# A change to a kernel

A Trainium2 kernel in raw Bass. Each change is traced through the code before it is run; then its result is given, and at the end why.

## The inputs

From the reference program:

~~~python
D_MODEL = 1024
BATCH = 1
SEQ = 256
DEPTH = 2
GRID_W = 64
CTX_LEN = 256
HEAD_DIM = 64
MIX_WIDTH = D_MODEL
N_MIX_HEADS = MIX_WIDTH // HEAD_DIM
N_DIR = 2
RET_HEADS = N_MIX_HEADS // 4
RET_WIDTH = RET_HEADS * HEAD_DIM
RET_CHUNK = 128
GDN_HEADS = N_MIX_HEADS // 4
GDN_WIDTH = GDN_HEADS * HEAD_DIM
GDN_CHUNK = 64
GDN_CONV = 5
SWA_HEADS = N_MIX_HEADS - RET_HEADS - GDN_HEADS
SWA_KV_HEADS = SWA_HEADS // 4
SWA_GROUP = SWA_HEADS // SWA_KV_HEADS
SWA_WIDTH = SWA_HEADS * HEAD_DIM
SWA_KV_WIDTH = SWA_KV_HEADS * HEAD_DIM
WINDOW = 128
ATTN_BLOCK = 128
ROPE_BASE = 10000.0
RET_COLS = 4 * RET_WIDTH
GDN_COLS = 4 * GDN_WIDTH + 2 * N_DIR * GDN_HEADS
SWA_COLS = SWA_WIDTH + 2 * SWA_KV_WIDTH
IN_COLS = RET_COLS + GDN_COLS + SWA_COLS
DENSE_FF = 2816
N_EXPERTS = 8
TOP_K = 2
EXPERT_FF = 3584
MOE_BLOCK = 128
N_DENSE_LAYERS = (DEPTH + 1) // 2
N_MOE_LAYERS = DEPTH // 2
EPS = 1e-6
kernel_name = 'hybrid_retention_deltanet_swa_moe_dit'
~~~

The reference program's inputs, by name, type and shape:

~~~text
x: float32 [1, 256, 1024]
c: float32 [1, 1024]
ctx: float32 [1, 256, 1024]
c_ctx: float32 [1024]
ada_w: float32 [2, 1024, 6144]
ada_b: float32 [2, 6144]
norm1_g: float32 [2, 1024]
w_in: float32 [2, 1024, 2832]
ret_decay: float32 [2, 2, 4]
ret_gn_g: float32 [2, 256]
gdn_conv_w: float32 [2, 5, 768]
gdn_a_log: float32 [2, 2, 4]
gdn_dt_bias: float32 [2, 2, 4]
gdn_norm_g: float32 [2, 64]
swa_sink: float32 [2, 8]
w_out: float32 [2, 1024, 1024]
norm2_g: float32 [2, 1024]
ffn_w1: float32 [1, 1024, 2816]
ffn_w3: float32 [1, 1024, 2816]
ffn_w2: float32 [1, 2816, 1024]
router_w: float32 [1, 1024, 8]
moe_w1: float32 [1, 8, 1024, 3584]
moe_w3: float32 [1, 8, 1024, 3584]
moe_w2: float32 [1, 8, 3584, 1024]
final_g: float32 [1024]
~~~

## The kernel

This version passes the check below. Parts that the changes do not touch are left out, as marked.

~~~python
from contextlib import ExitStack
import numpy as np
import concourse.bass as bass
from concourse import mybir
F32 = mybir.dt.float32
I32 = mybir.dt.int32
ALU = mybir.AluOpType
ACT = mybir.ActivationFunctionType
AX_X = mybir.AxisListType.X
P = 128
D = 1024
DT = D // P
CTX = 256
LAT = 256
TOK = CTX + LAT
# ... lines 16 to 22 left out
EXPERTS = 8
EFF = 3584
EC = EFF // 512
GROUP = 32
GROUPS = (3, 2, 4, 3, 3, 3, 3, 1)
BY_COUNT = (5, 0, 2, 3, 4, 1, 6)
SPILL = 4
WHOLE = (0, 1, 2, 3)
PLAN = ((0, WHOLE), (1, WHOLE), (2, WHOLE), (7, (0, 1)), (3, WHOLE), (4, WHOLE), (5, WHOLE), (7, (2, 3)), (6, WHOLE))
STATIC = len(PLAN)
ITEMS = EXPERTS + SPILL
WC = 1024
WCHUNKS = 4
NEG = -1e30
SLOT = 4096
COND = 38
NSLOT = 7
HALVES = 2 * NSLOT
UNITS = 8
LAG = 3
# ... lines 43 to 49 stand in the diff
    CONST[_name] = (_at, _n)
    _at += _n
NCONST = _at
NEARLY = CONST["centre"][0]
FF_PARTS = ((0, 12), (12, 22))
def steps(d):
    return [(t, c) for t in (0, 1, 2, 3) for c in (0, 1)] if d == 0 else \
        [(t, c) for t in (1, 0, 3, 2) for c in (1, 0)]
V_ADAB, V_N1, V_N2, V_CONV, V_RETG, V_FIN, V_GDNG, V_C, V_CC, NVEC = 0, 48, 56, 64, 94, 96, 104, 105, 113, 121
def const_table():
    t = np.zeros((P, NCONST), np.float32)
    def put(name, a):
        o, n = CONST[name]
        t[:, o:o + n] = np.asarray(a, np.float32).reshape(P, n)
    r = np.arange(P)
    row, col = r[:, None], r[None, :]
    same = row // CHUNK == col // CHUNK
    put("ident", np.eye(P))
    put("ones", np.ones((P, P)))
    put("centre", np.eye(P) - (row // HD == col // HD) / HD)
    put("head2", (row // HD == np.arange(2)[None, :]) / HD)
    put("incl0", same & (row <= col))
    put("incl1", same & (row >= col))
    put("half0", row < CHUNK)
    put("half1", row >= CHUNK)
    put("same", same)
    def in_chunk(m):
        return m[row, row // CHUNK * CHUNK + np.arange(CHUNK)[None, :]]
    put("neg0", in_chunk(np.where(col >= row, 0.0, NEG)))
    put("neg1", in_chunk(np.where(col <= row, 0.0, NEG)))
    put("eye", in_chunk(np.eye(P)))
    put("before", row < col)
    put("iota", np.broadcast_to(col, (P, P)))
    lv = [(col // b == row // b + 1) & ((col // b) % 2 == 1) for b in LEVELS]
    put("level", np.stack([in_chunk(m | m.T) for m in lv], 1))
    kept = [(col // b == row // b) & np.where(row // b % 2 == 0, row >= col, row <= col) for b in LEVELS[1:]]
    put("keep", np.stack([in_chunk(m) for m in kept], 1))
    put("tri", np.stack([in_chunk(row <= col), in_chunk(row >= col)], 1))
    j = np.arange(256).reshape(2, P).T[:, :, None]
    i = np.arange(256)[None, None, :]
    put("diff", i - j)
    put("diag2", 1.0 + (i == j))
    put("band", np.where(np.abs(i - j) <= 128, 0.0, NEG))
    n = np.arange(LAT, dtype=np.float32)
    inv = np.float32(10000.0) ** (-np.arange(16, dtype=np.float32) / np.float32(16))
    f = r % 32
    ang = np.where(f[:, None] < 16, (n // 64)[None, :], (n % 64)[None, :]).astype(np.float32) * inv[f % 16][:, None]
    put("cos", np.cos(ang))
# ... lines 98 to 103 stand in the diff
    return t
def needed(l):
    return 0 if l == 0 else CTX
class Ledger:
    def __init__(self, nc, ctx, known):
        self.nc, self.ctx, self.known = nc, ctx, known
        self.sems, self.count, self.at = {}, {}, {}
    def sem(self, name):
        if name not in self.sems:
            self.sems[name] = self.ctx.enter_context(self.nc.semaphore(name))
# ... lines 114 to 119 left out
    def when(self, name, key):
        if self.known is None:
# ... lines 122 to 126 left out
    def noted(self, name, key, default):
        return self.at.get((name, key), default) if self.known is None else self.known.at[name, key]
def build(nc, A, out, ctab, known):
    ctx = ExitStack()
    with ctx:
        L = Ledger(nc, ctx, known)
        mark, when = L.mark, L.when
        def sb(name, n, dt=F32):
            return ctx.enter_context(nc.sbuf_tensor(name, [P, n], dt))
        ring = sb("ring", NSLOT * SLOT)
        xT = sb("xT", DT * TOK)[:, :].rearrange("p (k n) -> p k n", k=DT)
        hbuf = sb("hT", DT * TOK)
        hT = hbuf[:, :].rearrange("p (k n) -> p k n", k=DT)
        oT = hT
        table = sb("table", NCONST)
        work = sb("work", 6192)
        gates = sb("gates", 2048)
        tmpA, tmpB = sb("tmpA", 512), sb("tmpB", 512)
        vecT = sb("vecT", 2 * P)
        mods = [sb(f"mods{l}", 96) for l in range(2)]
        cond = sb("cond", DT * COND)
        arow = sb("arow", 512)
        one = sb("one", 1)
        rows = sb("rows", 64)
        small = sb("small", 616)
        ints = sb("ints", 12, I32)
        psum = [ctx.enter_context(nc.psum_tensor(f"bank{i}", [P, 512], F32)) for i in range(8)]
        def const(name, i=None):
            o, n = CONST[name]
            return table[:, o:o + n] if i is None else table[:, o + i * CHUNK:o + (i + 1) * CHUNK]
        ident = const("ident")
        eps = const("eps")
# ... lines 159 to 257 left out
        hrow = work[:, 0:2048].rearrange("p (t n) -> p t n", t=2)
        osb = work[:, 0:2048]
        yrow = work[:, 2048:3072]
        pick = work[:, 3072:3328]
        wpick = work[:, 3328:4352]
        spread = work[:, 4352:5376]
        route = tmpA[:, :]
        router_mod = arow[:, 0:DT * GROUP].rearrange("p (k n) -> p k n", k=DT)
        raw_rows = arow[:, DT * GROUP:DT * GROUP + LAT]
# ... lines 267 to 272 stand in the diff
            sm_at[0] += n
            return small[:, sm_at[0] - n:sm_at[0]]
        ab = sml(64)
        spz, spe, spl = sml(32), sml(32), sml(32)
        gl = sml(32)
        beta = sml(32)
        gex = sml(128)
        gcs = sml(32)
        kdf = sml(32)
# ... lines 282 to 291 left out
        router = sb("router", 64)[:, :].rearrange("p (k e) -> p k e", k=DT)
# ... lines 293 to 303 left out
        itemf = small[:, 352:352 + 6 * (ITEMS + 1)]
        items = itemf.rearrange("p (i u) -> p i u", i=6)
        poolone = sb("poolone", 1)
# ... lines 307 to 332 left out
        for l in range(2):
# ... lines 334 to 350 left out
            if l == 0:
                s = 3
                for f0, f1 in FF_PARTS:
# ... lines 354 to 358 left out
                    for f in range(f0, f1, 4):
                        m = min(4, f1 - f)
                        v = slot(s)[:, 0:m * D].rearrange("p (q n) -> p q n", q=m)
                        load(("down", f), s, [(v, A["ffn_w2"][0][f * P:(f + m) * P, :].rearrange(
                            "(q p) n -> p q n", p=P))])
                        s = 3 + (s - 2) % 4
        phase_done = ctx.enter_context(nc.semaphore("phase_done"))
        AFTER_PHASE = {("up", 0): 2}
        moe_used = ctx.enter_context(nc.semaphore("moe_used"))
# ... lines 368 to 377 stand in the diff
            return c == WCHUNKS - 1
        def half(s):
            return ring[:, s * SLOT // 2:(s + 1) * SLOT // 2]
        def stream(chunks):
            order = []
            for i, c in enumerate(chunks):
                order += [("w13", c, b) for b in range(4)] if joint(c) else \
                    [("w1", c, b) for b in parts(c)] + [("w3", c, b) for b in parts(c)]
# ... lines 386 to 390 left out
        def chunks_of(u):
            return PLAN[u][1] if type(u) is int else WHOLE
        def pieces_before(u):
            return sum(len(stream(c)) for _, c in PLAN[:u]) if type(u) is int else (u - 1) * NPIECE
        def chunks_before(u):
            return sum(len(c) for _, c in PLAN[:u]) if type(u) is int else (u - 1) * 4
        def column(u):
            return PLAN[u][0] if type(u) is int and u < STATIC else u - 1
        def moe_slot(u, n):
            return ((pieces_before(u) if type(u) is int else 0) + n + 4) % HALVES
# ... lines 401 to 404 left out
        def slot_fills(u, n):
            s = moe_slot(u, n)
            if type(u) is int:
# ... lines 408 to 411 left out
            return (u - 1) * each + (landed(fixed, len(fixed) - 1, s) - EXPERTS * each + landed(stream(WHOLE), n, s))
# ... lines 413 to 415 left out
        assert pieces_before(STATIC) == EXPERTS * NPIECE and chunks_before(STATIC) == 4 * EXPERTS
        def width(c):
            return WC // 4 if c < WCHUNKS - 1 else WC // 8
        def both_halves(b, m):
            return psum[b][:, 0:m * 2 * P].rearrange("p (g a n) -> p g a n", a=2, n=P)
        def groups(u):
            return GROUPS[PLAN[u][0]] if type(u) is int and u < STATIC else 4
        block = ctx.enter_context(nc.Block())
        uses = [0] * 8
        was_read = set()
        def open_bank(pe, key, b):
# ... lines 427 to 430 left out
            L.note("turn", key, uses[b])
            return psum[b]
        def filled(key):
            return mark(f"bank_full{L.at['bank', key]}", key)
        def bank(key):
            return psum[L.noted("bank", key, 0)]
# ... lines 437 to 442 left out
        def drained(key):
            return L.sem(f"bank_read{L.noted('bank', key, 0)}"), L.noted("turn", key, 1)
# ... lines 445 to 458 left out
        def _(sp):
            for t in range(TT):
                src = A["ctx"] if t < 2 else A["x"]
                sp.dma_start(xin[:, t * D:(t + 1) * D], src[0, (t % 2) * P:(t % 2 + 1) * P, :])\
                    .then_inc(*mark("x_in", t, 16))
            held = {}
            for key, s, pieces in loads:
                if key == ("sq", 0):
                    sp.dma_start(table[:, NEARLY:NCONST], ctab[:, NEARLY:NCONST])\
# ... lines 468 to 480 left out
            def expert(u, e):
                w1e = w1[bass.ds(e, 1)].rearrange("o (k p) n -> p (o k) n", p=P)
                w3e = w3[bass.ds(e, 1)].rearrange("o (k p) n -> p (o k) n", p=P)
                w2e = w2[bass.ds(e, 1)].rearrange("o (k p) n -> p (o k) n", p=P)
                for n, (kind, c, b) in enumerate(stream(chunks_of(u))):
                    s = moe_slot(u, n)
                    if type(u) is int and u == 0 and n < HALVES:
# ... lines 488 to 507 left out
            for u in range(STATIC):
                if u == 1:
                    sp.wait_ge(ints_ready, 1)
                i = column(u)
                expert(u, sp.value_load(ints[0:1, i:i + 1], min_val=0, max_val=EXPERTS - 1) if u else 0)
            n_over = sp.value_load(ints[0:1, 0:1], min_val=0, max_val=SPILL)
            with sp.Fori(0, SPILL) as o:
                with sp.If(o < n_over):
                    e = sp.value_load(ints[0:1, bass.ds(o + EXPERTS, 1)], min_val=0, max_val=EXPERTS - 1)
                    expert(o + STATIC, e)
            for t in range(2):
                for q in range(2):
                    sp.wait_ge(*drained(("out", t, q)))
                sp.dma_start(out[0, t * P:(t + 1) * P, :], osb[:, t * D:(t + 1) * D]).then_inc(out_stored, 16)
            sp.wait_ge(out_stored, 32)
        @block.tensor
        def _(pe):
# ... lines 525 to 530 left out
            def mm(o, w, x, start=True, stop=True):
                return nc.tensor.matmul(o, w, x, start=start, stop=stop)
            def turn(o, x, n=P):
                return nc.tensor.transpose(o, x, ident[0:n, 0:n])
            def turn_vectors(l):
                pe.wait_ge(*when(f"vec_in{l}", l))
                o = product(("vec", l))
                turn(o[:, 0:NVEC], vrows[0:NVEC, l * P:(l + 1) * P], NVEC).then_inc(*filled(("vec", l)))
            ada_at = [0]
            def ada(count):
                for _ in range(count):
# ... lines 542 to 549 left out
                    for c in range(4):
                        k = 4 * half + c
                        ins = mm(psum[5][32 * c:32 * c + 32, :], condv[:, k, 6 - 2 * j:38 - 2 * j],
# ... lines 553 to 560 left out
            def ada_turn(l, g):
                pe.wait_ge(*drained(("ada", l, g)))
                o = product(("adaT", l, g), range(6))
                for c in range(4):
                    ins = mm(o[:, 8 * c:8 * c + 8], arow[:, c * P:(c + 1) * P], const("fold"))
                ins.then_inc(*filled(("adaT", l, g)))
            def raw_logits():
                pe.wait_ge(*when("router_scaled", 0))
                o = product("raw")
                for half in range(2):
                    for j in range(4):
                        k = 4 * half + j
                        pe.wait_ge(*drained(("wo", 1, k)))
                        ins = mm(o[GROUP * j:GROUP * (j + 1), 0:LAT], router_mod[:, k, :], xT[:, k, CTX:TOK],
                                 half == 0, half == 1)
                ins.then_inc(*filled("raw"))
            def logits():
                pe.wait_ge(*when("router_shift", 0))
                o = product("logits")
                mm(o[:, 16:24], const("ones"), shift_row)
                pe.wait_ge(*drained("raw"))
                for t in range(2):
                    ins = mm(o[:, 8 * t:8 * t + 8], raw_rows[:, t * P:(t + 1) * P], const("fold"))
                ins.then_inc(*filled("logits"))
            def norm(n, lo=0):
# ... lines 586 to 589 left out
                for t in range(lo // P, TT):
                    ins = mm(o[:, t:t + 1], squares(n)[:, 0, t * P:(t + 1) * P], const("ones")[:, 0:1])
# ... lines 592 to 596 left out
                for t in range(lo // P, TT):
                    ins = mm(o[:, t * P:(t + 1) * P], rstd[:, t:t + 1].to_broadcast([P, P]), ident)
                ins.then_inc(*filled(("rstd", n)))
            def by_channel(key, w, c, x, lo=0, n=None, ks=range(DT), banks=range(8)):
                o = product(key, banks)
                for k in ks:
                    if n is not None:
# ... lines 604 to 641 left out
            def window(l):
# ... lines 643 to 656 left out
                def turn_probs(j):
                    for p in range(2):
                        pe.wait_ge(*when("probs", (l, j, p)))
                        o = product(("pt", l, j, p), range(6))
                        for k in range(2 if pairs[j][1] < 2 else 4):
                            ins = turn(o[:, k * P:(k + 1) * P], prob(2 * j + p, 512)[:, k * P:(k + 1) * P])
                        ins.then_inc(*filled(("pt", l, j, p)))
                def values(j):
# ... lines 665 to 668 left out
                    o = psum[6 + m % 2]
# ... lines 670 to 692 left out
            def gate_sums(l):
# ... lines 694 to 696 left out
                for d in range(2):
                    mm(o[:, 16 * d:16 * d + 16], const(f"incl{d}"), gl[:, 16 * d:16 * d + 16])
                mm(o[:, 32:64], const("same"), gl)
                for j, name in enumerate(("half0", "half1")):
                    ins = mm(o[:, 64 + 32 * j:96 + 32 * j], const(name).to_broadcast([P, P]), gl)
# ... lines 702 to 717 left out
            def retention(l):
# ... lines 719 to 746 left out
                for i in range(2):
# ... lines 748 to 750 left out
                    mm(product(("rmean", l, i), range(6))[:, lo:TOK], const("centre"), oraw2[i][:, lo:TOK])\
# ... lines 752 to 755 left out
            def head_scale(which, l, squared, banks):
                tiles = range(needed(l) // P, TT)
                o = product((which + "var", l), banks)
                for i in range(2):
                    pe.wait_ge(*when("head_square", (which, l, i)))
                    for t in tiles:
                        at = (2 * t + i) * 2
                        ins = mm(o[:, at:at + 2], squared[i][:, t * P:(t + 1) * P], const("head2"))
# ... lines 764 to 767 left out
                for i in range(2):
                    o = product((which + "scale", l, i), banks)
                    for t in tiles:
                        for q in range(2):
                            ins = mm(o[q * HD:(q + 1) * HD, t * P:(t + 1) * P],
                                     hroot[:, t, i, q:q + 1].to_broadcast([P, HD]), ident)
# ... lines 774 to 776 left out
            def delta_prepare(l):
                for c in range(6):
                    pe.wait_ge(*when("conv_silu", (l, c)))
                for t in range(TT):
                    for part, cs in enumerate((range(4), range(4, 6))):
                        key = ("ct", l, t, part)
                        o = product(key)
                        for j, c in enumerate(cs):
                            ins = turn(o[:, j * P:(j + 1) * P], acc2[:, c, t * P:(t + 1) * P])
# ... lines 786 to 788 left out
                for t in range(TT):
# ... lines 790 to 792 left out
                    for j in range(4):
                        ins = turn(o[:, j * P:(j + 1) * P], tok[:, t, j * P:(j + 1) * P])
# ... lines 795 to 797 left out
            def between(l, n, part):
# ... lines 799 to 813 left out
                for k in ks:
                    ins = mm(psum[L.at["bank", key]][:, CTX:TOK], w[:, k, (n % 4) * P:(n % 4 + 1) * P],
# ... lines 816 to 819 left out
            def delta(l):
# ... lines 821 to 824 left out
                for t, d in BOTH:
# ... lines 826 to 828 left out
                    for j in range(4):
                        ins = turn(o[:, j * P:(j + 1) * P], kbuf(d, t)[:, j * P:(j + 1) * P])
# ... lines 831 to 833 left out
                    for h in range(4):
                        at = 16 * d + 4 * t + h
                        for cs in CHUNKS:
                            ins = mm(o[cs, h * CHUNK:(h + 1) * CHUNK], gl[:, at:at + 1].to_broadcast([P, CHUNK]),
                                     const(f"incl{d}")[:, cs])
# ... lines 839 to 872 left out
                for t in range(TT):
                    pe.wait_ge(*when("ST_first", (l, t)))
                    by_chunk(("T0", l, t), ((0, gS(t)[:, 256:512], lambda h: const("eye")),))
# ... lines 876 to 916 left out
                for n in range(8):
# ... lines 918 to 936 left out
                    for d, (t, c) in enumerate(at_step):
# ... lines 938 to 943 left out
                        for i in range(2):
                            at = i * P + c * CHUNK
                            for p in range(2):
                                hp = slice(p * HD, p * HD + HD)
                                ins = mm(psum[6 + d][hp, at:at + CHUNK], states[hp, d, i, :],
# ... lines 949 to 968 left out
                    for i in range(2):
                        for d, (t, c) in enumerate(at_step):
# ... lines 971 to 974 left out
                            for p in range(2):
                                h = 2 * i + p
                                ins = mm(psum[6 + d][p * HD:p * HD + HD, at:at + CHUNK],
# ... lines 978 to 998 left out
            def out_project(l, lo):
                for i in range(2):
                    pe.wait_ge(*when("mixed", (l, i)))
                for n in range(2):
                    pe.wait_ge(*weights(("wo", l, n)))
                    for c in range(4):
                        m = 4 * n + c
                        if l == 0 and m < EARLY:
                            for k in (2, 3):
                                ins = mm(psum[L.at["bank", ("wo", 0, m)]][:, :], kslot(where["wo", 0, 0])[:, k, m * P:(m + 1) * P], oT[:, k, :], False, k == 3)
# ... lines 1009 to 1014 left out
            def ffn():
                for half, (f0, f1) in enumerate(FF_PARTS):
# ... lines 1017 to 1048 left out
                    for f in range(f0, f1, 4):
# ... lines 1050 to 1054 left out
                        w = slot(where["down", f])[:, 0:m * D].rearrange("p (q n) -> p q n", q=m)
                        for d in range(DT):
                            for q in range(m):
                                ins = mm(psum[d][:, :], w[:, q, d * P:(d + 1) * P], hidT(f + q - f0),
# ... lines 1059 to 1076 left out
            for k in range(DT):
                o = product(("x", k))
                for t in range(TT):
                    ins = turn(o[:, t * P:(t + 1) * P], xin[:, t * D + k * P:t * D + (k + 1) * P])
# ... lines 1081 to 1118 left out
            mm(o[:, 0:8], const("before"), sel[:, 0, :])
            mm(o[:, 8:16], const("ones"), sel[:, 0, :], True, False)
            mm(o[:, 8:16], const("before"), sel[:, 1, :], False, True)
            mm(o[:, 16:24], const("ones"), sel[:, 0, :], True, False)
            mm(o[:, 16:24], const("ones"), sel[:, 1, :], False, True).then_inc(*filled(key))
            for q in range(2):
                pe.wait_ge(*when("mod", (3, 4 * q + 3)))
                for t in range(2):
                    key = ("row", t, q)
                    o = product(key)
                    for j in range(4):
                        ins = turn(o[:, j * P:(j + 1) * P], hT[:, 4 * q + j, CTX + t * P:CTX + (t + 1) * P])
# ... lines 1131 to 1133 left out
            for t in range(2):
                for q in range(2):
                    pe.wait_ge(*drained(("row", t, q)))
            def gather(u):
                n = GROUP * groups(u)
                for q in range(2):
                    for j in range(4):
                        for t in range(2):
                            ins = mm(psum[q][:, j * P:j * P + n],
# ... lines 1143 to 1148 stand in the diff
                G = groups(u)
                for g in range(G):
                    for half in range(2):
                        for j in range(4):
                            rows_of = slice(GROUP * j, GROUP * j + GROUP)
                            ins = mm(psum[4 + j][:, half * 256:(half + 1) * 256],
                                     yrow[rows_of, g * 256 + half * P:g * 256 + (half + 1) * P],
                                     spread[rows_of, g * 256:(g + 1) * 256], g == 0 and half == 0, g == G - 1 and half == 1)
                ins.then_inc(moe_scattered, 1)
            def item(u, deferred):
                G = groups(u)
                cs, at0 = chunks_of(u), chunks_before(u)
                first_item = type(u) is int and u == 0
# ... lines 1162 to 1166 left out
                def up(kind, c):
                    bank0 = 0 if kind == "w1" else 2
                    n = width(c)
                    for b in parts(c):
                        nk = DT // len(parts(c))
                        w = piece(kind, c, b).rearrange("p (k n) -> p k n", k=nk)
                        for g in range(G):
                            o = psum[bank0 + g * n // 512]
                            at = g * n % 512
                            for k in range(nk):
                                for j in range(4):
                                    ins = mm(o[GROUP * j:GROUP * (j + 1), at:at + n],
                                             hg[:, nk * b + k, GROUP * g:GROUP * (g + 1)], w[:, k, j * n:(j + 1) * n],
# ... lines 1180 to 1182 left out
                def up_both(c, bs):
                    n = width(c)
                    for b in bs:
                        w = piece("w13", c, b).rearrange("p (k a n) -> p k a n", k=2, a=2)
                        for g in range(G):
                            at = g * 2 * n % 512
                            o = psum[g * 2 * n // 512][:, at:at + 2 * n].rearrange("p (a n) -> p a n", a=2)
                            for k in range(2):
                                for j in range(4):
                                    ins = mm(o[GROUP * j:GROUP * (j + 1)],
                                             hg[:, 2 * b + k, GROUP * g:GROUP * (g + 1)], w[:, k, :, j * n:(j + 1) * n],
# ... lines 1194 to 1202 left out
                def lin_up(i):
                    if i or not first_item:
                        pe.wait_ge(moe_hid_ready, at0 + i)
                    up("w3", cs[i])
                def turn_hidden(i):
                    pe.wait_ge(moe_hid_ready, at0 + (i + 1))
                    if i:
                        pe.wait_ge(moe_hidT_ready, at0 + i)
                    elif not first_item:
                        pe.wait_ge(moe_added, u * 4)
                    if i == len(cs) // 2:
                        pe.wait_ge(moe_spread_ready, u + 1)
                    for x in range(G * width(cs[i]) // P):
                        ins = turn(psum[4 + x // 4][:, x % 4 * P:(x % 4 + 1) * P], hid[:, x * P:(x + 1) * P])
                    ins.then_inc(moe_turned, 1)
# ... lines 1218 to 1223 stand in the diff
                        for q in range(2):
                            j, x = divmod(2 * b + q, per)
                            for g in range(G):
                                at = (g * per + x) * P + j * GROUP
                                for s in range(4):
                                    ins = mm(psum[6 + g // 2][GROUP * s:GROUP * (s + 1), g % 2 * 256:(g % 2 + 1) * 256],
                                             mhT[:, at:at + GROUP], w[:, q, s * 256:(s + 1) * 256],
                                             (i, b, q) == (0, 0, 0) and g % 2 == 0,
                                             (i, b, q) == (len(cs) - 1, parts(c)[-1], 1) and (g % 2 == 1 or g == G - 1))
                        ins.then_inc(moe_used, 1)
                def turn_spread():
                    pe.wait_ge(moe_sel_ready, u + 2)
                    for x in range(2 * G):
                        g, t = divmod(x, 2)
                        ins = turn(psum[4 + x // 4][:, x % 4 * P:(x % 4 + 1) * P],
                                   wpick[:, (t * 4 + g) * P:(t * 4 + g + 1) * P])
                    ins.then_inc(moe_spread, 1)
                n, mid = len(cs), len(cs) // 2
                gate_up(0)
# ... lines 1243 to 1248 stand in the diff
                    if i == mid + 1:
                        turn_spread()
                    if joint(cs[i]):
                        pe.wait_ge(moe_silu_ready, at0 + i)
                        up_both(cs[i], (0, 1))
                        turn_hidden(i - 1)
                        up_both(cs[i], (2, 3))
                        continue
                    gate_up(i)
                    turn_hidden(i - 1)
                    lin_up(i)
                down(n - 2)
                if n == mid + 1:
                    turn_spread()
                turn_hidden(n - 1)
# ... lines 1264 to 1270 stand in the diff
            for u in range(STATIC):
                item(u, u > 0)
            scatter(STATIC - 1)
            pe.wait_ge(ints_ready, 1)
            n_over = pe.value_load(ints[0:1, 0:1], min_val=0, max_val=SPILL)
            with pe.Fori(0, SPILL) as o:
                with pe.If(o < n_over):
                    pe.wait_ge(moe_silu_ready, o * 4 + 4 * EXPERTS)
                    gather(o + STATIC)
                    item(o + STATIC, False)
                    scatter(o + STATIC)
            for q in range(2):
                pe.wait_ge(*when("final_rows", q))
                for t in range(2):
                    key = ("out", t, q)
                    o = open_bank(pe, key, 2 * t + q)
                    for j in range(4):
                        ins = turn(o[:, j * P:(j + 1) * P], xT[:, 4 * q + j, CTX + t * P:CTX + (t + 1) * P])
                    ins.then_inc(*filled(key))
        @block.scalar
        def _(act):
# ... lines 1292 to 1294 left out
            def preload_sqrt():
                step(fn(one[:, 0:1], eps, ACT.Sqrt))
            act.dma_start(table[:, 0:NEARLY], ctab[:, 0:NEARLY]).then_inc(*mark("early_in", 0, 16))
# ... lines 1298 to 1337 left out
            def norm(n, lo=0):
# ... lines 1339 to 1348 left out
                fn(root[:, lo // P:TT], bank(("ss", n))[:, lo // P:TT], ACT.Sqrt, bias=eps, scale=1.0 / D)\
# ... lines 1350 to 1367 left out
            def project(l):
# ... lines 1369 to 1399 left out
                fn(spl, spe, ACT.Ln, bias=table[:, CONST["ones"][0]:CONST["ones"][0] + 1])\
                    .then_inc(*mark("gate_exps", l))
            def decays(l, h):
# ... lines 1403 to 1405 left out
                step(fn(m[:, 0:512], const("diff"), ACT.Exp, scale=lgt[:, h:h + 1], bias=l256[:, h:h + 1]))
                fn(growth(h), const("diff"), ACT.Exp, scale=ln1[:, h:h + 1], bias=l256[:, 4 + h:5 + h])\
# ... lines 1408 to 1464 left out
            def head_root(which, l):
                t0 = needed(l) // P
                act.wait_ge(*full((which + "var", l)))
                fn(hroot[:, t0:TT], bank((which + "var", l))[:, 4 * t0:16].rearrange("p (t i q) -> p t i q", i=2, q=2),
                   ACT.Sqrt, bias=eps).then_inc(*read((which + "var", l)))
            def delta_prepare(l):
# ... lines 1471 to 1478 left out
                fn(ssq, ssq, ACT.Sqrt, bias=eps).then_inc(*mark("qk_root", l))
# ... lines 1480 to 1531 left out
            def phase_leave():
                step(fn(one[:, 0:1], eps, ACT.Copy))
# ... lines 1534 to 1552 left out
                phase_enter(2 * l + 2)
                if l:
                    act.dma_start(final_gain, A["final_g"].rearrange("(a b) -> a b", a=4).partition_broadcast(P))\
                        .then_inc(*mark("gain_in", 0, 16))
                norm(2 * l + 1, needed(l))
                if l == 0:
                    ffn()
            for q in range(2):
                for t in range(2):
# ... lines 1562 to 1567 stand in the diff
                step(fn(wexp[:, t, :], lgts[:, t, :], ACT.Exp, bias=nm1[:, t:t + 1]))
            settle()
            fn(one[:, 0:1], eps, ACT.Copy).then_inc(*mark("route_exp", 0))
            def rows_out(u):
                n = GROUP * groups(u)
                for q in range(2):
                    act.wait_ge(moe_gathered, u * 2 + (q + 1))
                    fn(hg[:, 4 * q:4 * q + 4, 0:n], psum[q][:, :].rearrange("p (k n) -> p k n", k=4)[:, :, 0:n],
                       ACT.Copy).then_inc(moe_rows_ready, 1)
            def item(u):
                G = groups(u)
                def two_banks(dst, b, n, f):
                    for at in range(0, n, 512):
                        ins = fn(dst[:, at:min(n, at + 512)], psum[b + at // 512][:, 0:min(n - at, 512)], f)
                    return ins
                cs, at0 = chunks_of(u), chunks_before(u)
                def silu(i):
                    act.wait_ge(moe_used, done_at(u, "w1", cs[i]))
                    if i or not (type(u) is int and u == 0):
# ... lines 1587 to 1611 left out
                if type(u) is int and u + 1 < STATIC:
                    rows_out(u + 1)
            rows_out(0)
            for u in range(STATIC):
                item(u)
            act.wait_ge(ints_ready, 1)
            n_over = act.value_load(ints[0:1, 0:1], min_val=0, max_val=SPILL)
            with act.Fori(0, SPILL) as o:
                with act.If(o < n_over):
                    rows_out(o + STATIC)
                    item(o + STATIC)
# ... lines 1623 to 1629 left out
            for t in range(2):
                act.wait_ge(*when("mean_square", t))
                fn(final_root[:, t:t + 1], final_root[:, t:t + 1], ACT.Sqrt, bias=eps, scale=1.0 / D)\
                    .then_inc(*mark("final_root", t))
        @block.vector
        def _(dve):
# ... lines 1636 to 1711 left out
            def rope(key, dst, name, mkey, lo=0):
# ... lines 1713 to 1716 left out
                step(v.tensor_tensor(tmpA[:, 0:LAT], b[:, CTX:TOK], const("cos"), ALU.mult))
                for q in range(4):
                    o = slice(32 * q, 32 * q + 32)
                    i = slice(32 * (q ^ 1), 32 * (q ^ 1) + 32)
                    ins = v.tensor_tensor(tmpB[o, 0:LAT], b[i, CTX:TOK], const("sin")[o, :], ALU.mult)
# ... lines 1722 to 1725 left out
                v.tensor_tensor(dst[:, CTX:TOK], tmpA[:, 0:LAT], tmpB[:, 0:LAT], ALU.add).then_inc(*mark(name, mkey))
# ... lines 1727 to 1772 left out
            def decay_args(l, h):
                m = dec(h)
                step(v.tensor_scalar(tmpA[:, :], const("diff"), lsum[:, h:h + 1], 0.0, ALU.mult, ALU.min))
                settle()
                v.scalar_tensor_tensor(out=m[:, 512:1024], in0=const("diff"), scalar=ln1[:, h:h + 1],
                                       in1=tmpA[:, :], op0=ALU.mult, op1=ALU.add)\
                    .then_inc(*mark("decay_args", (l, h)))
            def decay_sums(l, h):
                m = dec(h)
                dve.wait_ge(*when("decays_exp", (l, h)))
                step(v.tensor_tensor(m[:, 512:1024], m[:, 512:1024], const("diag2"), ALU.mult))
                step(v.tensor_tensor(m[:, 0:512], m[:, 0:512], growth(h), ALU.add))
            def window(l):
                pairs = window_pairs(l)
                def scored(j):
# ... lines 1788 to 1790 left out
                    for p in range(2):
# ... lines 1792 to 1794 left out
                        if t >= 2:
                            far = slice(640 - 128 * t, 768 - 128 * t)
                            step(v.tensor_tensor(b[:, far], b[:, far],
                                                 const("band")[:, 128:256] if t == 2 else const("band")[:, 256:384],
# ... lines 1799 to 1910 left out
            def delta(l):
# ... lines 1912 to 1951 left out
                for t in range(TT):
                    dve.wait_ge(*when("MT", (l, 0, t)))
                    v.tensor_tensor(gS(t)[:, 256:512].rearrange("p (h n) -> p h n", h=4),
                                    const("eye").unsqueeze(1).broadcast_to([P, 4, CHUNK]),
                                    gMT(0, t).rearrange("p (h n) -> p h n", h=4), ALU.subtract)\
                        .then_inc(*mark("ST_first", (l, t)))
                def halves(lv, t):
                    v.tensor_tensor(gEF(t).rearrange("p (x n) -> p x n", n=CHUNK), gS(t).rearrange("p (x n) -> p x n", n=CHUNK),
                                    const("keep", lv - 1).unsqueeze(1).broadcast_to([P, 8, CHUNK]), ALU.mult)\
# ... lines 1961 to 1965 left out
                for lv in range(1, 6):
                    cols = slice(256 if lv == 5 else 0, 512)
                    for t in range(TT):
# ... lines 1969 to 1976 left out
                        v.tensor_tensor(gEF(t).rearrange("p (d h n) -> p d h n", d=2, h=4),
                                        gS(t)[:, 256:512].rearrange("p (h n) -> p h n", h=4).unsqueeze(1)
                                        .broadcast_to([P, 2, 4, CHUNK]),
                                        const("tri").rearrange("p (d n) -> p d n", d=2).unsqueeze(2)
# ... lines 1981 to 2142 left out
            ex = const("expert")
            step(v.tensor_tensor(less, ex.unsqueeze(1).broadcast_to([P, 8, 8]),
                                 ex.unsqueeze(2).broadcast_to([P, 8, 8]), ALU.is_lt))
            step(v.memset(itemf, 0.0))
            dve.wait_ge(*full("raw"))
            v.tensor_copy(raw_rows, bank("raw")[:, 0:LAT]).then_inc(*read("raw"))
# ... lines 2149 to 2172 left out
            step(v.tensor_tensor(level, a, b, ALU.is_equal))
# ... lines 2174 to 2198 left out
            def picks(u):
                n = GROUP * groups(u)
                for t in range(2):
                    v.tensor_scalar(pick[:, t * P:t * P + n], const("iota")[:, 0:n],
                                    itemf[:, bass.ds(column(u) + t * (ITEMS + 1), 1)],
                                    itemf[:, bass.ds(column(u) + (2 + t) * (ITEMS + 1), 1)],
                                    ALU.is_equal, ALU.mult).then_inc(moe_picks, 1)
            def weighted_picks(u):
                G = groups(u)
                for t in range(2):
                    v.tensor_scalar(wpick[:, t * 512:t * 512 + G * P].rearrange("p (g j s) -> p g j s", g=G, j=4),
                                    const("iota")[:, 0:GROUP * G].rearrange("p (g s) -> p g s", g=G).unsqueeze(2)
                                    .broadcast_to([P, G, 4, GROUP]),
                                    itemf[:, bass.ds(column(u) + t * (ITEMS + 1), 1)],
                                    itemf[:, bass.ds(column(u) + (4 + t) * (ITEMS + 1), 1)],
                                    ALU.is_equal, ALU.mult).then_inc(moe_picks, 1)
            picks(0)
            step(v.reduce_max(nm1, lgts, AX_X))
            dve.wait_ge(moe_picks, 2)
# ... lines 2218 to 2225 left out
            step(v.tensor_tensor(c2, a, b, ALU.is_equal))
# ... lines 2227 to 2233 left out
            step(v.tensor_tensor(c2, rank[:, 0:7].unsqueeze(1).broadcast_to([P, 7, 7]),
                                 const("turn_at").unsqueeze(2).broadcast_to([P, 7, 7]), ALU.is_equal))
# ... lines 2236 to 2262 left out
            step(v.tensor_tensor(over, rank, const("room"), ALU.is_gt))
            step(v.tensor_scalar(third, rank[:, 0:1], float((GROUPS[0] + 4) * GROUP), None, ALU.is_gt))
# ... lines 2265 to 2270 left out
            step(v.tensor_tensor(cmp2[:, 0:SPILL, :], rank.unsqueeze(1).broadcast_to([P, SPILL, 8]),
                                 ex[:, 0:SPILL].unsqueeze(2).broadcast_to([P, SPILL, 8]), ALU.is_equal))
# ... lines 2273 to 2277 left out
            step(v.tensor_scalar(third_at, ex[:, 0:SPILL], n_spill, third, ALU.is_equal, ALU.mult))
# ... lines 2279 to 2288 left out
            step(v.tensor_tensor(c1, which, const("room").unsqueeze(1).broadcast_to([P, SPILL, 8]), ALU.mult))
# ... lines 2290 to 2292 left out
            step(v.scalar_tensor_tensor(out=nm4, in0=third_at, scalar=float(4 * GROUP), in1=nm4, op0=ALU.mult, op1=ALU.add))
            settle()
            for t in range(2):
                step(v.tensor_tensor(items[:, t, 8:8 + SPILL], items[:, t, 8:8 + SPILL], nm4, ALU.subtract))
            step(v.tensor_tensor(c1, which, intf[:, 0:8].unsqueeze(1).broadcast_to([P, SPILL, 8]), ALU.mult))
            settle()
            step(v.reduce_sum(intf[:, 8:8 + SPILL], c1, AX_X))
            settle()
# ... lines 2301 to 2306 stand in the diff
                    dve.wait_ge(moe_added, u * 4)
                for k in range(DT):
                    ins = v.scalar_tensor_tensor(out=xT[:, k, CTX:TOK], in0=psum[4 + k // 2][:, k % 2 * LAT:(k % 2 + 1) * LAT],
                                                 scalar=modv[1][:, 40 + k, 0:1], in1=xT[:, k, CTX:TOK],
                                                 op0=ALU.mult, op1=ALU.add)
                    if k % 2:
                        ins.then_inc(moe_added, 1)
            def item(u, deferred):
                G = groups(u)
                cs, at0 = chunks_of(u), chunks_before(u)
                def multiply(i):
# ... lines 2318 to 2322 left out
                            x = hid[:, b * 256:b * 256 + m * P].rearrange("p (g n) -> p g n", n=P)
                            ins = v.tensor_tensor(x, x, both_halves(b, m)[:, :, 1, :], ALU.mult)
                        ins.then_inc(moe_hid_ready, 1)
                        return
                    n = G * width(cs[i])
                    for at in range(0, n, 512):
                        to = min(n, at + 512)
                        ins = v.tensor_tensor(hid[:, at:to], hid[:, at:to], psum[2 + at // 512][:, 0:to - at], ALU.mult)
                    ins.then_inc(moe_hid_ready, 1)
# ... lines 2332 to 2337 stand in the diff
                dve.sem_inc(moe_sel_ready, 1)
                for i in range(1, len(cs)):
                    multiply(i)
                dve.wait_ge(moe_used, pieces_before(u) + len(stream(cs)))
                for at in range(0, G * 256, 512):
                    to = min(G * 256, at + 512)
                    ins = v.tensor_copy(yrow[:, at:to], psum[6 + at // 512][:, 0:to - at])
                ins.then_inc(moe_y_ready, 1)
            for u in range(STATIC):
                item(u, u > 0)
            add_rows(STATIC - 1)
            n_over = dve.value_load(ints[0:1, 0:1], min_val=0, max_val=SPILL)
            with dve.Fori(0, SPILL) as o:
                with dve.If(o < n_over):
                    item(o + STATIC, False)
                    add_rows(o + STATIC)
            for q in range(2):
                dve.wait_ge(moe_added, n_over * 4 + 4 * STATIC - 2 + 2 * q)
# ... lines 2356 to 2362 left out
            for t in range(2):
# ... lines 2364 to 2366 left out
                for q in range(2):
                    key = ("out", t, q)
                    dve.wait_ge(*full(key))
                    v.scalar_tensor_tensor(out=osb[:, t * D + q * 512:t * D + (q + 1) * 512].rearrange("p (a b) -> p a b", a=2),
# ... lines 2371 to 2374 left out
        def _(pool):
# ... lines 2376 to 2418 left out
            def delta(l):
# ... lines 2420 to 2426 left out
                for t, d in BOTH:
                    pool.wait_ge(*drained(("dec", l, d, t)))
                    x = grp(gP1[d], t, 256).rearrange("p (h n) -> p h n", h=4)
                    g.tensor_tensor(x, x, const(f"neg{d}").unsqueeze(1).broadcast_to([P, 4, CHUNK]), ALU.add)\
# ... lines 2431 to 2433 left out
                for lv in range(6):
                    for t in range(TT):
# ... lines 2436 to 2441 left out
                        g.tensor_tensor(gMT(lv, t).rearrange("p (h n) -> p h n", h=4),
                                        gAT(0, t).rearrange("p (h n) -> p h n", h=4),
                                        const("level", lv).unsqueeze(1).broadcast_to([P, 4, CHUNK]), ALU.mult)\
# ... lines 2445 to 2456 left out
                            .then_inc(*mark("kd", (l, d, t)))
            for l in range(2):
                conv(l)
                window(l)
                if l == 0:
                    pool.wait_ge(*when("table_in", "all"))
                phase_leave()
                phase_enter(2 * l + 1)
# ... lines 2465 to 2470 stand in the diff
        'gdn_a_log', 'gdn_dt_bias', 'gdn_norm_g', 'swa_sink', 'w_out', 'norm2_g', 'ffn_w1', 'ffn_w3', 'ffn_w2',
        'router_w', 'moe_w1', 'moe_w3', 'moe_w2', 'final_g']
def kernel(**inputs):
    import numpy as _np
    import concourse.bacc as _bacc
    from concourse import mybir as _mybir
    from concourse.bass_utils import run_bass_kernel_spmd as _run
    arrays = {f"in_{n}_dram": _np.ascontiguousarray(inputs[n]) for n in _INS}
    arrays["const_table"] = const_table()
    known = None
    for _ in range(2):
        nc = _bacc.Bacc("TRN2", target_bir_lowering=False, num_devices=1)
        A = {n: nc.dram_tensor(f"in_{n}_dram", inputs[n].shape, _mybir.dt.float32, kind="ExternalInput").ap()
             for n in _INS}
        table = nc.dram_tensor("const_table", (P, NCONST), _mybir.dt.float32, kind="ExternalInput").ap()
        out = nc.dram_tensor("out_0_dram", (1, LAT, D), _mybir.dt.float32, kind="ExternalOutput").ap()
        known = build(nc, A, out, table, known)
    r = _run(nc, [arrays], core_ids=[0])
    return r.results[0]["out_0_dram"]
~~~

## The check

Each version is built for the chip and then run in the instruction-level simulator with its race detector on. The run must end, and the outputs must be finite and agree with the reference within bounds. A version can fail by a data race, a semaphore race, a deadlock, NaN or inf, wrong values, a read of memory that it has not written, or a refusal by the build. The simulator fills memory that was never written with NaN and refuses most reads of bytes that still belong to an earlier tile. The race detector takes semaphore waits and drains, with what follows from them, as order. Queue order serves between TensorE's matmuls and transposes, except in the row-tile case below; on another engine it does not order a compute instruction's write after an earlier compute instruction's read, whatever the distance. It also counts as data races, when nothing orders them, two engines on one PSUM bank and 32-partition quadrant, reads included; two matmuls from different row tiles of one tiling mode into one bank and quadrant; and two Pool instructions in which different Q7 cores both read or both write the same 16 partitions, the cores being counted from each operand's start partition. A wait on an engine's compute instruction covers its earlier compute instructions. Most reads of SBUF or PSUM bytes last written under another tensor's name are refused, padding included.

## Change 1, to the kernel above

~~~diff
--- before.py
+++ after.py
@@ -43,7 +43,7 @@
 LEVELS = (1, 2, 4, 8, 16, 32)
 CONST = {}
 _at = 0
-for _name, _n in (("ident", P), ("ones", P), ("eps", 1), ("expert", 8), ("turn_at", 7), ("room", 8), ("fold", 8), ("centre", P), ("head2", 2), ("incl0", P), ("incl1", P), ("half0", 1),
+for _name, _n in (("ident", P), ("ones", P), ("eps", 1), ("expert", 8), ("token", 2), ("turn_at", 7), ("room", 8), ("fold", 8), ("centre", P), ("head2", 2), ("incl0", P), ("incl1", P), ("half0", 1),
                   ("half1", 1), ("neg0", CHUNK), ("neg1", CHUNK), ("eye", CHUNK), ("before", P), ("iota", P), ("same", P),
                   ("level", 6 * CHUNK), ("keep", 5 * CHUNK), ("tri", 2 * CHUNK), ("diff", 512), ("diag2", 512),
                   ("band", 512), ("cos", LAT), ("sin", LAT)):
@@ -98,6 +98,7 @@
     put("sin", np.sin(ang) * np.where(r % 64 < 32, -1.0, 1.0)[:, None])
     put("eps", np.full((P, 1), EPS))
     put("expert", np.broadcast_to(np.arange(8), (P, 8)))
+    put("token", np.stack([r, r + P], 1))
     put("turn_at", np.broadcast_to(BY_COUNT, (P, 7)))
     put("room", np.broadcast_to(np.array(GROUPS) * GROUP, (P, 8)))
     put("fold", row % 32 == np.arange(8)[None, :])
@@ -267,6 +268,13 @@
         shift_row, shift_prod = tmpB[:, 0:8], tmpB[:, 8:72]
         bias_row = tmpB[:, 72:80]
         hid, mhT = gates[:, 0:1024], gates[:, 1024:2048]
+        spare = table[:, CONST["diff"][0]:CONST["diff"][0] + 2 * D]
+        moe_index = sb("moe_index", EXPERTS - 1, I32)
+        token_rows = nc.dram_tensor("token_rows", (LAT, D), F32).ap()
+        def index_pick(col, t):
+            return spare[:, ((col - 1) * 2 + t) * P:((col - 1) * 2 + t + 1) * P]
+        def fetched(u):
+            return spare[:, u % 2 * D:u % 2 * D + D]
         hg = hT[:, :, 0:P]
         sm_at = [0]
         def sml(n):
@@ -368,10 +376,12 @@
         moe_slot_full = [ctx.enter_context(nc.semaphore(f"moe_slot_full{s}")) for s in range(HALVES)]
         (moe_sel_ready, moe_gathered, moe_rows_ready, moe_spread, moe_spread_ready, moe_silu_ready,
          moe_hid_ready, moe_turned, moe_hidT_ready, moe_y_ready, moe_scattered, moe_added, ints_ready,
-         out_stored, moe_picks) = [ctx.enter_context(nc.semaphore(n)) for n in (
+         out_stored, moe_picks, rows_stored, index_picked, index_summed, index_ready, rows_fetched1, rows_fetched2) = [
+             ctx.enter_context(nc.semaphore(n)) for n in (
              "moe_sel_ready", "moe_gathered", "moe_rows_ready", "moe_spread", "moe_spread_ready",
              "moe_silu_ready", "moe_hid_ready", "moe_turned", "moe_hidT_ready", "moe_y_ready",
-             "moe_scattered", "moe_added", "ints_ready", "out_stored", "moe_picks")]
+             "moe_scattered", "moe_added", "ints_ready", "out_stored", "moe_picks",
+             "rows_stored", "index_picked", "index_summed", "index_ready", "rows_fetched1", "rows_fetched2")]
         def parts(c):
             return range(4) if c < WCHUNKS - 1 else range(2)
         def joint(c):
@@ -1143,6 +1153,20 @@
                                      hrow[:, t, (4 * q + j) * P:(4 * q + j + 1) * P],
                                      pick[:, t * P:t * P + n], t == 0, t == 1)
                     ins.then_inc(moe_gathered, 1)
+            def turn_fetched(u):
+                n = GROUP * groups(u)
+                pe.wait_ge((rows_fetched2, rows_fetched1)[u % 2], 16 * ((u + 1) // 2))
+                for q in range(2):
+                    for j in range(4):
+                        ins = turn(psum[q][:, j * P:j * P + n],
+                                   fetched(u)[0:n, (4 * q + j) * P:(4 * q + j + 1) * P], n)
+                    ins.then_inc(moe_gathered, 1)
+            def index_sums():
+                pe.wait_ge(index_picked, 2 * (EXPERTS - 1))
+                for col in range(1, EXPERTS):
+                    for t in range(2):
+                        ins = mm(psum[7][:, col - 1:col], index_pick(col, t), const("token")[:, t:t + 1], t == 0, t == 1)
+                ins.then_inc(index_summed, 1)
             def scatter(u):
                 pe.wait_ge(moe_y_ready, u + 1)
                 pe.wait_ge(moe_spread_ready, u + 1)
@@ -1218,6 +1242,8 @@
                 def down(i):
                     c = cs[i]
                     pe.wait_ge(moe_hidT_ready, at0 + (i + 1))
+                    if first_item and i == 0:
+                        pe.wait_ge(index_ready, 1)
                     per = width(c) // P
                     for b in parts(c):
                         w = piece("w2", c, b).rearrange("p (q n) -> p q n", q=2)
@@ -1243,6 +1269,8 @@
                 if deferred:
                     scatter(u - 1)
                 lin_up(0)
+                if first_item:
+                    index_sums()
                 for i in range(1, n):
                     if i > 1:
                         down(i - 2)
@@ -1264,7 +1292,7 @@
                 if type(u) is int and u + 1 < STATIC:
                     pe.wait_ge(moe_silu_ready, at0 + n)
                     pe.wait_ge(moe_hid_ready, at0 + n)
-                    gather(u + 1)
+                    turn_fetched(u + 1)
                 down(n - 1)
             pe.wait_ge(moe_sel_ready, 1)
             gather(0)
@@ -1562,6 +1590,10 @@
                     key = ("row", t, q)
                     act.wait_ge(*full(key))
                     fn(hrow[:, t, q * 512:(q + 1) * 512], bank(key)[:, :], ACT.Copy).then_inc(*read(key))
+            for t in range(2):
+                for q in range(2):
+                    act.wait_ge(*drained(("row", t, q)))
+                act.dma_start(token_rows[t * P:(t + 1) * P, :], hrow[:, t, :]).then_inc(rows_stored, 16)
             step(fn(one[:, 0:1], eps, ACT.Exp))
             act.wait_ge(*when("route_max", 0))
             for t in range(2):
@@ -2301,6 +2333,12 @@
             step(v.tensor_tensor(intf[:, 0:1], n_spill, third, ALU.add))
             settle()
             v.tensor_copy(ints[:, 0:12], intf).then_inc(ints_ready, 1)
+            for col in range(1, EXPERTS):
+                for t in range(2):
+                    v.tensor_scalar(index_pick(col, t), const("iota"),
+                                    itemf[:, bass.ds(col + t * (ITEMS + 1), 1)],
+                                    itemf[:, bass.ds(col + (2 + t) * (ITEMS + 1), 1)],
+                                    ALU.is_equal, ALU.mult).then_inc(index_picked, 1)
             def add_rows(u):
                 dve.wait_ge(moe_scattered, u + 1)
                 if not (type(u) is int and u == 0):
@@ -2332,6 +2370,9 @@
                 if deferred:
                     add_rows(u - 1)
                 multiply(0)
+                if type(u) is int and u == 0:
+                    dve.wait_ge(index_summed, 1)
+                    v.tensor_copy(moe_index[:, :], psum[7][:, 0:EXPERTS - 1]).then_inc(index_ready, 1)
                 weighted_picks(u)
                 picks(u + 1)
                 dve.wait_ge(moe_picks, u * 4 + 6)
@@ -2465,6 +2506,15 @@
                 delta(l)
                 phase_leave()
                 phase_enter(2 * l + 2)
+            pool.wait_ge(rows_stored, 32)
+            pool.wait_ge(index_ready, 1)
+            for u in range(1, STATIC):
+                n, col = GROUP * groups(u), column(u)
+                if u > 2:
+                    pool.wait_ge(moe_gathered, 2 * (u - 1))
+                g.indirect_dma_start(fetched(u)[0:n, :], None, token_rows,
+                                     bass.IndirectOffsetOnAxis(ap=moe_index[0:n, col - 1:col], axis=0))\
+                    .then_inc((rows_fetched2, rows_fetched1)[u % 2], 16)
         assert len(was_read) == sum(uses)
         return L
 _INS = ['x', 'c', 'ctx', 'c_ctx', 'ada_w', 'ada_b', 'norm1_g', 'w_in', 'ret_decay', 'ret_gn_g', 'gdn_conv_w',
~~~

### Trace

**Step 1. Inventory.**
- Constants: `("token", 2)` goes in before `centre`; `put("token", …)` fills it.
- `spare` is 2·D columns of `table` from `diff`; `moe_index` is a new [P, 7] I32 tensor; `token_rows` is a new DRAM tensor; `index_pick` and `fetched` are views of `spare`.
- Six new semaphores.
- PE: `turn_fetched` (banks 0, 1, `moe_gathered`), `index_sums` (bank 7), a wait in `down`, and calls of both; `gather(u + 1)` goes in static items.
- ACT: two DMAs of `hrow` to `token_rows`.
- DVE: 14 index picks after `ints`; a copy of bank 7 to `moe_index` in item 0.
- Pool: eight indirect DMAs into `fetched(u)`.

**Step 2. Does `spare` fit?** From `diff` on: 512 + 512 + 512 + 256 + 256 = 2048 = 2·D, the exact end of `table`. `index_pick` reaches column ((7−1)·2+1+1)·128 = 1792. `fetched` takes 0:1024 for even u and 1024:2048 for odd u. `token` lies below `centre`, so ACT's `table[:, 0:NEARLY]` load brings it, and `NEARLY` is read from `CONST`. All in bounds.

**Step 3. SBUF space.** NCONST is now 4134, so `table` is 16536 bytes. Printed tensors: ring 114688, xT and hT 32768, table 16536, work 24768, gates 8192, tmpA/B 4096, vecT 1024, mods 768, cond 1216, arow 2048, one 4, rows 256, small 2464, ints 48, router 256, poolone 4, moe_index 28. The sum is 209164 against about 208 KiB. Growth is 36 bytes. Allocations on omitted lines cannot be summed; about 3,600 bytes stay free on what is printed.

**Step 4. Are the old readers of `spare` finished before DVE overwrites it?** `diff` is read by ACT and DVE in `decays`/`decay_args`, `diag2` by DVE in `decay_sums`, `band` in `window`, `cos`/`sin` in `rope`, all in layer work. The picks come after the routing arithmetic, which needs layer 1's residual and therefore those results. DVE's own reads precede the `settle()` just before `v.tensor_copy(ints…)`. Omitted lines could hold another alias of `table`; none is printed.

**Step 5. Index picks.** The scalars come from `itemf`, columns `col` and mask columns `2 + t`, the ones `picks` uses. Their last writes stand before the `settle()`. Each pick is [128 tokens, 128 slots] of 0/1. First trip: col 1, t 0, columns 0:128. Last: col 7, t 1, columns 1664:1792. The 14 increments match `2 * (EXPERTS - 1)` = 14.

**Step 6. `index_sums` values.** `mm(psum[7][:, col-1:col], index_pick, token[:, t:t+1], t == 0, t == 1)` gives, for each slot, the sum of pick × token number, with K = 128, M = 128, N = 1. Each column's two-matmul group closes before the next starts, so the next `first_mm` clearing the bank's bits does no harm: the Trainium skill's PSUM page says bits are cleared, not data. Values are integers 0 to 255, exact in fp32 and in the I32 copy. Empty slots give 0 and so fetch row 0, a finite row; `wpick` is zero there, so it is scattered with weight zero.

**Step 7. Can another engine still be in bank 7?** Earlier DVE reads are covered by the `index_picked` wait, since they precede the picks on DVE. ACT's last rotating reads are the row copies, and PE waits `drained(("row", t, q))` before `gather`. Item 0's `up` uses banks 0–3 and `turn_hidden` banks 4–5. After the sums, DVE waits `index_summed`, copies, and raises `index_ready`; `down(0)`, the first writer of banks 6–7, waits for it. Its first call is at i = 2. No collision remains.

**Step 8. Can the new waits lock?** PE runs `lin_up(0)`, then waits for 14 picks, which DVE issues before `item(0)` and which depend on no expert work. DVE `multiply(0)` needs `lin_up(0)`, already issued, then `index_summed`, the next thing on PE. PE's later `turn_hidden(0)` needs `multiply(0)`, already passed. The order is acyclic.

**Step 9. `token_rows`.** ACT waits `drained` for all four row copies, its own completions, before each store reads `hrow`. Both stores add 16 to `rows_stored`; Pool waits 32, the full total, so both have landed. `osb` shares `hrow`'s bytes, but DVE's `osb` writes follow the items, whose rows PE awaited through Pool's fetches, issued after `rows_stored`. Row t·128+p equals `token`'s r + t·P.

**Step 10. Indirect DMAs and slot reuse.** u = 1: n = 64, col 1, `fetched(1)`, `rows_fetched1`. u = 2: n = 128, col 2, `rows_fetched2`. Both follow `index_ready`, hence the sums' reads of these bytes. u = 3: n = 32, col 7, waits `moe_gathered` ≥ 4. `gather(0)` gives 2 and `turn_fetched(1)` gives 4, so slot 1 has been read. u = 8: n = 96, col 6, waits 14, reached by `turn_fetched(6)`. PE waits for u = 1, 2, 3, 7, 8 are 16, 16, 32, 64, 64; even u's have four fetches and odd u's four. Two DMAs on one semaphore are never in flight together, because the second follows PE's wait on the first. The DMA page warns of just that sharing, so it does not bite. Plain indirect DMA on GpSimd is the route that page names, with unrepeated destinations.

**Step 11. `turn_fetched`.** It transposes `fetched(u)[0:n, 128 columns]`, exactly the n rows fetched, through `ident[0:n, 0:n]` to [128, n] at `j * P`; `rows_out` reads `[:, :, 0:n]`. The K of 32, 64 or 96 is at row 0 each time, so no two row tiles meet within the call. Against K = 128 matmuls in banks 0–1, is queue order lacking? Before it stand `moe_silu_ready` and `moe_hid_ready` waits, after those products were read. After it come ACT's copies, which the next item's rows depend on. Semaphores separate them. Two increments per call keep `rows_out`'s u·2+q+1.

**Step 12. What the removed gather leaves.** `pick` is still rewritten by `picks(u + 1)`, and `moe_picks` counts stand. `gather(9)` in the spill loop follows item 8's `turn_spread`, which waited `moe_sel_ready` 10, so `picks(9)` is complete. `gather(0)` and `pick`'s rewriting are ordered by `multiply(0)`.

**Step 13. Builder items.** `index_sums` opens no rotating bank, so `len(was_read) == sum(uses)` holds. ACT's `drained` reads recorded turns of existing keys. The total semaphore count cannot be formed from printed lines; six are added.

**Step 14. Weighing.** No fault is found. The riskiest new access is Pool's fetch overwriting `spare` while index picks or an earlier fetch are being read; `pool.wait_ge(index_ready, 1)` and `pool.wait_ge(moe_gathered, 2 * (u - 1))` close it. Residual doubt is in unseen aliases and the builder's handling of the internal DRAM tensor. The forecast is a pass.

Verdict before the run: it passes the check (chance of passing: 85 in 100).

### Result

The version passed the check. It also gave the right result on a Trainium2 chip.

## Why change 1 passed

A near version failed with a semaphore race:

~~~text
SemaphoreRace: PE (I-8825) waits for semaphore $135 rows_fetched >= 16, which can be met by Pool (I-22629) (incremented it to 16) and also by Pool (I-22632) (incremented it to 32): on hardware the wait may pass after either.
~~~

From that version to this one:

~~~diff
--- before.py
+++ after.py
@@ -377,10 +377,10 @@
         (moe_sel_ready, moe_gathered, moe_rows_ready, moe_spread, moe_spread_ready, moe_silu_ready,
          moe_hid_ready, moe_turned, moe_hidT_ready, moe_y_ready, moe_scattered, moe_added, ints_ready,
-         out_stored, moe_picks, rows_stored, index_picked, index_summed, index_ready, rows_fetched) = [
+         out_stored, moe_picks, rows_stored, index_picked, index_summed, index_ready, rows_fetched1, rows_fetched2) = [
              ctx.enter_context(nc.semaphore(n)) for n in (
              "moe_sel_ready", "moe_gathered", "moe_rows_ready", "moe_spread", "moe_spread_ready",
              "moe_silu_ready", "moe_hid_ready", "moe_turned", "moe_hidT_ready", "moe_y_ready",
              "moe_scattered", "moe_added", "ints_ready", "out_stored", "moe_picks",
-             "rows_stored", "index_picked", "index_summed", "index_ready", "rows_fetched")]
+             "rows_stored", "index_picked", "index_summed", "index_ready", "rows_fetched1", "rows_fetched2")]
         def parts(c):
             return range(4) if c < WCHUNKS - 1 else range(2)
@@ -1156,5 +1156,5 @@
             def turn_fetched(u):
                 n = GROUP * groups(u)
-                pe.wait_ge(rows_fetched, 16 * u)
+                pe.wait_ge((rows_fetched2, rows_fetched1)[u % 2], 16 * ((u + 1) // 2))
                 for q in range(2):
                     for j in range(4):
@@ -2515,5 +2515,5 @@
                 g.indirect_dma_start(fetched(u)[0:n, :], None, token_rows,
                                      bass.IndirectOffsetOnAxis(ap=moe_index[0:n, col - 1:col], axis=0))\
-                    .then_inc(rows_fetched, 16)
+                    .then_inc((rows_fetched2, rows_fetched1)[u % 2], 16)
         assert len(was_read) == sum(uses)
         return L
~~~

The place most easily broken is the count that PE waits on while two fetches are in flight. Pool issues u = 1 and u = 2 back to back, since `if u > 2:` gates neither against the other.

The near version put both on `rows_fetched`, and PE waited for `16 * u`. The message says the wait for 16 can be met by Pool I-22629, reaching 16, or by I-22632, reaching 32; these are likely the fetches for u = 1 and u = 2. The rule is in the message, and the Trainium skill's DMA page gives the hardware reason: engines finish independently, so a later DMA's early increments can fill an earlier one's count.

Here `(rows_fetched2, rows_fetched1)[u % 2]` separates odd from even. Within one parity, u = 3 waits `moe_gathered` ≥ 4, which `turn_fetched(1)` raises only after its wait for 16 on `rows_fetched1`. So no increment past 16 exists while that wait is open. The last even fetch, u = 8, waits for 14, raised by `turn_fetched(6)` after its wait for 48, and PE then waits for 64. The same gate protects the `fetched(u)` bytes from being overwritten while still in use.

This version gave the right result on a chip. The near version on a chip: not run.

The trace in hindsight. Step 10 decided it: it counted the fetches per parity and found that "the second follows PE's wait on the first", which is what the near version lacked. Step 14 ranked the overwriting of `spare` as the riskiest access rather than the shared count.

Step 11 is false in "The K of 32, 64 or 96": u = 2 takes column 2, `GROUPS[2]` = 4, so n = 128 there as well. Every operand still starts at row 0. Step 9 overstates one wait: the first store waits `drained` only for the two row copies of tile 0, which are the ones it reads, and not for all four.

Steps 3, 4, 5, 7 and 13 rested partly on left-out lines: other allocations, aliases of `table`, the last `itemf` writes, late bank readers and the semaphore total. The pass settles that this build has room, accepts the internal DRAM tensor, and shows no race there.

To carry over. When a change issues DMAs ahead of their consumer, check that each semaphore has at most one DMA not yet awaited, by its consumer or by the engine that issues the next, unless the wait is for the full total of all of them, as Pool's wait for 32 on `rows_stored` is: here, one semaphore per buffer slot, with the next issue into that slot gated on a signal raised after the consumer's wait.
